# A change to a kernel

A Trainium2 kernel in raw Bass for eight cores. Each change is traced through the code before it is run; then its result is given, and at the end why.

## The inputs

From the reference program:

~~~python
D_MODEL = 1024
BATCH = 16
SEQ = 256
DEPTH = 4
DEC_BATCH = 8
DEC_SEQ = 1024
PAST_LEN = 256
GRID_W = 64
N_HEADS = 8
N_KV_HEADS = 2
HEAD_DIM = 64
GQA_GROUP = N_HEADS // N_KV_HEADS
ATTN_W = N_HEADS * HEAD_DIM
KV_W = N_KV_HEADS * HEAD_DIM
POOL_WINDOWS = (2, 4, 8, 16)
N_POOL_GROUPS = 4
POOL_W = D_MODEL // 2
POOL_GROUP_W = POOL_W // N_POOL_GROUPS
MIX_W = ATTN_W + POOL_W
IN_W = ATTN_W + 2 * KV_W + POOL_W
D_FF = 2816
CONV_W = 3
WINDOW = 128
BLOCK = 128
ROPE_BASE = 10000.0
LN_EPS = 1e-5
DEEPNORM_ALPHA = (2 * DEPTH) ** 0.25
DEEPNORM_BETA = (8 * DEPTH) ** -0.25
ATTN_SCALE = HEAD_DIM ** -0.5
NEG_INF = -1e30
def setup_inputs(seed: int = 0) -> dict:
    key = jax.random.key(seed)
    ks = jax.random.split(key, 24)
    f32 = jnp.float32
    def nrm(k, shape, scale):
        return jax.random.normal(k, shape, f32) * scale
    x_prompt = nrm(ks[0], (BATCH, SEQ, D_MODEL), 1.0)
    x_sample = nrm(ks[1], (DEC_BATCH, DEC_SEQ, D_MODEL), 1.0)
    cache_k = nrm(ks[2], (DEC_BATCH, DEPTH, PAST_LEN, N_KV_HEADS, HEAD_DIM), 1.0)
    cache_v = nrm(ks[3], (DEC_BATCH, DEPTH, PAST_LEN, N_KV_HEADS, HEAD_DIM), DEEPNORM_BETA)
    c = nrm(ks[4], (DEC_BATCH, D_MODEL), 1.0)
    c_ctx = nrm(ks[5], (D_MODEL,), 1.0)
    w_mod = nrm(ks[6], (DEPTH, D_MODEL, 6 * D_MODEL), 0.5 * D_MODEL ** -0.5)
    b_mod = nrm(ks[7], (DEPTH, 6 * D_MODEL), 0.01)
    cols = jnp.arange(IN_W)
    v_cols = (cols >= ATTN_W + KV_W) & (cols < ATTN_W + 2 * KV_W)
    w_in = nrm(ks[8], (DEPTH, D_MODEL, IN_W), D_MODEL ** -0.5) * jnp.where(v_cols, DEEPNORM_BETA, 1.0)
    attn_sink = nrm(ks[9], (DEPTH, N_HEADS), 0.5)
    w_pool = nrm(ks[10], (DEPTH, N_POOL_GROUPS, POOL_GROUP_W, POOL_GROUP_W), POOL_GROUP_W ** -0.5)
    pool_scale = 1.0 + nrm(ks[11], (DEPTH, POOL_W), 0.1)
    w_out = nrm(ks[12], (DEPTH, MIX_W, D_MODEL), DEEPNORM_BETA * MIX_W ** -0.5)
    ln1_g = 1.0 + nrm(ks[13], (DEPTH, D_MODEL), 0.05)
    ln1_b = nrm(ks[14], (DEPTH, D_MODEL), 0.02)
    w_up = nrm(ks[15], (DEPTH, D_MODEL, 2 * D_FF), D_MODEL ** -0.5)
    conv_w = jnp.array([0.0, 1.0, 0.0], f32)[None, :, None] + nrm(ks[16], (DEPTH, CONV_W, 2 * D_FF), 0.3)
    conv_b = nrm(ks[17], (DEPTH, 2 * D_FF), 0.02)
    w_down = nrm(ks[18], (DEPTH, D_FF, D_MODEL), DEEPNORM_BETA * D_FF ** -0.5)
    ln2_g = 1.0 + nrm(ks[19], (DEPTH, D_MODEL), 0.05)
    ln2_b = nrm(ks[20], (DEPTH, D_MODEL), 0.02)
    return {'x_prompt': x_prompt, 'x_sample': x_sample, 'cache_k': cache_k, 'cache_v': cache_v,
            'c': c, 'c_ctx': c_ctx, 'w_mod': w_mod, 'b_mod': b_mod, 'w_in': w_in,
            'attn_sink': attn_sink, 'w_pool': w_pool, 'pool_scale': pool_scale, 'w_out': w_out,
            'ln1_g': ln1_g, 'ln1_b': ln1_b, 'w_up': w_up, 'conv_w': conv_w, 'conv_b': conv_b,
            'w_down': w_down, 'ln2_g': ln2_g, 'ln2_b': ln2_b}
~~~

## The kernel

This version passes the check below. Parts that the changes do not touch are left out, as marked.

~~~python
from contextlib import ExitStack
import numpy as np
import concourse.bass as bass
import concourse.mybir as mybir
from concourse.bass_utils import run_bass_kernel_spmd
F32 = mybir.dt.float32
BF16 = mybir.dt.bfloat16
AF = mybir.ActivationFunctionType
ALU = mybir.AluOpType
DEPTH = 4
D = 1024
NTOK = 1536
ALPHA = (2 * DEPTH) ** 0.25
EPSP = 1e-5 / (ALPHA * ALPHA)
# ... lines 15 to 17 left out
HALF_PAIRS = (14, 8)
V_BMOD = 0
V_PSC = 192
V_LN1G = 208
V_LN1B = 240
V_LN2G = 272
V_LN2B = 304
V_CW = 336
V_CB = 864
V_COND = 1040
V_ROWS = 1152
K_A1, K_B1, K_G1P, K_G2P, K_A2, K_B2, K_OP1, K_OP2 = range(8)
# ... lines 30 to 35 left out
    def up(self, key, by=1):
        self.n += by
        self.at[key] = self.n
        return self.h, by
class Dry:
    def then_inc(self, h, by):
        return self
    def matmul(self, *a, **k):
        return self
# ... lines 45 to 51 left out
    def wait_ge(self, sem, key):
        if not self.real:
            return
        v = sem.at[key]
        if v > self.met.get(sem.name, 0):
            self.met[sem.name] = v
            self.op.wait_ge(sem.h, v)
def seg(name):
    return (0, 512, 2, 256, 0) if name == 'P' else (512, 1024, 1, 1024, 1)
def skewed(units, nst, reverse=True):
# ... lines 62 to 68 left out
class Plan:
    def __init__(self):
        self.fills = []
        self.at = {}
# ... lines 73 to 78 stand in the diff
        for pc in range(4):
            self.fill(('mod', 0, pc), pinned)
        self.x0 = [self.slot() for _ in range(9 + 12)]
        self.mods = {}
        for pc in range(4):
            self.mods[0, pc] = self.slot()
            self.used(('mod', 0, pc))
# ... lines 86 to 92 stand in the diff
            prev[i] = key
        self.pool = [x for _, x in sorted(todo, key=lambda x: x[0])]
    def used(self, *keys):
        self.pos += 1
        for key in keys:
            self.done[key] = self.pos
    def fill(self, key, pinned):
        while True:
            i = self.ringn % NS
            self.ringn += 1
            if i not in pinned:
                break
        self.at[key] = i
        self.fills.append((key, i))
        return i
    def slot(self):
# ... lines 109 to 123 stand in the diff
                self.fill(('mod', 0, c), pinned)
# ... lines 125 to 134 stand in the diff
        units, acc = [], 0
        qb = [(b * 256 + q * 128, [('P', b * 2 + kb, None) for kb in range(2)]) for b in range(2) for q in range(2)]
        for i in range(8):
# ... lines 138 to 142 left out
        for q0, kbl in qb:
            for kvh in range(2):
                groups = [kbl[g:g + 2] for g in range(0, len(kbl), 2)]
                for gi, grp in enumerate(groups):
                    units.append((q0, kvh, grp, gi == 0, gi == len(groups) - 1, acc % 4))
                acc += 1
# ... lines 149 to 175 stand in the diff
                    for dc in (2 * dcp, 2 * dcp + 1):
                        for sg in 'PS':
                            up.append((hf, 'down', dc, dcp, sg, self.slot()))
                            self.used(('dn1', l, dcp))
                if l + 1 < DEPTH:
# ... lines 181 to 186 left out
        while l + 1 < DEPTH and npc < 12:
            self.fill(('mod', l + 1, npc), pinned)
            self.mods[l + 1, npc] = self.slot()
            up.append((1, 'mod', npc))
            self.done['mod', l + 1, npc] = self.pos
            npc += 1
# ... lines 193 to 200 stand in the diff
    x_in = dt("x_in", [NTOK, D], F32, kind="ExternalInput").ap()
    ck = dt("ck", [DEPTH, 256, 128], F32, kind="ExternalInput").ap()
    cv = dt("cv", [DEPTH, 256, 128], F32, kind="ExternalInput").ap()
    vecpack = dt("vecpack", [V_ROWS, 128], F32, kind="ExternalInput").ap()
    sink_d = dt("sink", [DEPTH, 8], F32, kind="ExternalInput").ap()
# ... lines 206 to 220 left out
    plan = Plan()
    st = ExitStack()
    with st:
        def sb(n, s, d):
            return st.enter_context(nc.sbuf_tensor(n, s, d))
        xT = sb("xT", [128, 8, NTOK], F32)
        hT = sb("hT", [128, 8, NTOK], BF16)
        vecs = sb("vecs", [128, V_ROWS], F32)
# ... lines 229 to 231 left out
        ident32 = sb("ident32", [128, 128], F32)
        identb = sb("identb", [128, 128], BF16)
        ones = sb("ones", [128, 128], BF16)
# ... lines 235 to 241 left out
        sinkL = [sb("sinkL%d" % i, [33, 128], BF16) for i in range(2)]
        scT = sb("scT", [128, 8, 2], BF16)
        modsT = [sb("modsT%d" % i, [128, 2, 48], F32) for i in range(2)]
        coef = sb("coef", [128, 2, 12, 2, 8], F32)
        ring = [sb("ring%d" % i, [128, 4096], BF16) for i in range(NS)]
# ... lines 247 to 252 stand in the diff
        U = sb("U", [128, UW], F32)
        ps = st.enter_context(nc.psum_tensor("ps", [128, 8, 512], F32))
        cur = [0]
# ... lines 256 to 265 left out
        qT = carve(3072, BF16, (4, NTOK))
# ... lines 267 to 269 left out
        kcT = carve(128, BF16)
        vcb = carve(256, BF16, (2, 256))
        p32 = carve(1040, F32)
        sA = carve(1040, F32)
        sB = carve(1040, F32)
        dTt = [carve(512, BF16) for _ in range(2)]
# ... lines 276 to 282 stand in the diff
        mT = carve(14 * 768, BF16, (14, NTOK))
        taS = [carve(1024, F32) for _ in range(2)]
# ... lines 285 to 291 stand in the diff
                 'ring0', 'ring1', 'ring2', 'ring3', 'ring4', 'wpool0', 'wpool1', 'cache', 'snk', 'kvo', 'yo0', 'yo1',
                 'sinkx', 'sinkd', 'vones', 'kctr', 'kcT', 'vcb', 'proj', 'evict', 'rot', 'rope', 'win', 'pads', 'poolmm',
                 'poolT', 'score', 'prob', 'pv', 'rcpd', 'rcpa', 'attn', 'outmm', 'resid', 'ysq', 'stat', 'mean',
                 'var', 'rstd', 'sub', 'norm', 'hA', 'hD', 'xaff', 'upmm', 'tap1', 'conv', 'silu', 'gated', 'downmm',
# ... lines 296 to 316 left out
        def cf(par, kind, cond, c):
            return coef[:, par, kind, cond, c:c + 1]
        def vcol(c):
            return vecs[:, c:c + 1]
        def rw(key, a=8):
# ... lines 322 to 324 left out
        def wd2(l, dq):
            return ring[plan.at['dn2', l, dq]][:, 0:8 * 512].rearrange("p (a b) -> p a b", a=8)
        def ring_free(key):
            kind, l = key[0], key[1]
# ... lines 329 to 337 stand in the diff
                return S.outmm, (l, 1, 2, 3 if key[2] == 0 else 7)
            if kind == 'up':
                return S.upmm, (l, key[2] + 1, 'S', 'g')
# ... lines 341 to 343 left out
        def sync_program(e):
            e.op.dma_start(ident32[:], ident_d).then_inc(*S.const.up(0, 16))
# ... lines 346 to 356 left out
            for l in range(DEPTH):
# ... lines 358 to 360 left out
                e.op.dma_start(cstage[:, 0, :, :], ck[l].rearrange("(b p) d -> p b d", p=128)).then_inc(*S.cache.up((l, 'k'), 16))
                e.op.dma_start(cstage[:, 1, :, :], cv[l].rearrange("(b p) d -> p b d", p=128)).then_inc(*S.cache.up(l, 16))
                e.op.dma_start(sink8[:], sink_d[l:l + 1, :]).then_inc(*S.snk.up(l, 16))
                e.wait_ge(S.evict, (l, 'kvp', 0, 'P'))
                for b in range(2):
                    e.op.dma_start(nk_out[b, l].rearrange("(k p) d -> p k d", p=128), kvst[:, 2 * b:2 * b + 2, 0:128]).then_inc(*S.kvo.up((l, b, 'k'), 16))
                    e.op.dma_start(nv_out[b, l].rearrange("(k p) d -> p k d", p=128), kvst[:, 2 * b:2 * b + 2, 128:256]).then_inc(*S.kvo.up((l, b), 16))
# ... lines 368 to 373 left out
        def gpsimd_program(e):
            e.op.dma_start(identb[:], ident_d).then_inc(*S.constb.up(0, 16))
            e.op.dma_start(maskb[:].rearrange("p a b -> p (a b)"), masks_d).then_inc(*S.constb.up('all', 16))
            def load(key, i, prev):
# ... lines 378 to 385 left out
                if kind == 'mod':
                    pc = key[2]
# ... lines 388 to 402 left out
                elif kind == 'up':
                    jA = key[2]
                    e.op.dma_start(rw(key)[:, :, 0:256], w_up[l, :, jA * 128:(jA + 2) * 128].rearrange("(k p) n -> p k n", p=128)).then_inc(*full.up(key, 16))
                    e.op.dma_start(rw(key)[:, :, 256:512], w_up[l, :, 2816 + jA * 128:2816 + (jA + 2) * 128].rearrange("(k p) n -> p k n", p=128)).then_inc(*full.up(key, 16))
# ... lines 407 to 409 left out
                else:
                    dq = key[2]
                    e.op.dma_start(wd2(l, dq), w_down[l, 14 * 128:22 * 128, dq * 512:(dq + 1) * 512].rearrange("(k p) n -> p k n", p=128)).then_inc(*full.up(key, 16))
            def gate(l, j, sg):
                c0, n, _, _, _ = seg(sg)
                ta, tg = gate_buffers(j, sg)
                e.wait_ge(S.silu, (l, j, sg))
                e.wait_ge(S.conv, (l, j, sg, 'a', 2))
# ... lines 418 to 426 stand in the diff
            held = {b: () for b in range(8)}
            def claim(banks, *freed):
                for b in banks:
                    for sem, key in held[b]:
                        e.wait_ge(sem, key)
                    held[b] = freed
            def two(s):
                return (2 * s, 2 * s + 1)
            def ringed(key):
                e.wait_ge(ringsem[plan.at[key]], key)
            def mods(l, pc):
# ... lines 438 to 445 left out
                m.then_inc(*S.modmm.up((l, pc)))
# ... lines 447 to 452 left out
            def hrhs(k, a, b):
                return hT[:, k, a:b]
            def h_ready(l, sg):
                if l == 0:
# ... lines 457 to 478 stand in the diff
                        elif kind == 'k':
                            claim(two(s), (S.evict, (l, 'k', 0, sg)))
                            ringed(('wkv', l))
                            feat(s, sg, [wkv[:, kk, 0:128] for kk in range(8)], hrhs).then_inc(*S.proj.up((l, 'k', 0, sg)))
                        elif kind == 'p':
                            claim(two(s), (S.evict, (l, 'p', c, sg)))
                            ringed(('wpp', l))
                            feat(s, sg, [wpp[:, kk, c * 128:(c + 1) * 128] for kk in range(8)], hrhs).then_inc(*S.proj.up((l, 'p', c, sg)))
                        elif kind == 'vs':
# ... lines 488 to 493 left out
                            m.then_inc(*S.proj.up((l, 'vs', 0, 'S')))
                        else:
# ... lines 496 to 501 left out
                            m.then_inc(*S.proj.up((l, 'kvp', 0, 'P')))
                    elif k == 3 and kind == 'p':
# ... lines 504 to 506 left out
                        e.wait_ge(S.win, (l, c, sg, 'd'))
# ... lines 508 to 510 left out
                    elif k == 3:
                        claim(two(s), (S.rope, (l, kind, c, 1, 1)))
                        e.wait_ge(S.const, 'all')
                        e.wait_ge(S.evict, (l, kind, c, 'S'))
# ... lines 515 to 517 left out
            def stage_b(l):
                e.wait_ge(S.constb, 'all')
                for k, n, (un, (q0, kvh, grp, first, last, acc)) in plan.B[l]:
                    h0 = kvh * 64
                    sl = 2 + un % 2
# ... lines 523 to 529 stand in the diff
                            for c in range(4):
                                e.wait_ge(S.rope, (l, 'q', c, 1, 2))
                            e.wait_ge(S.rope, (l, 'k', 0, 1, 2))
                            e.wait_ge(S.kcT, l)
# ... lines 534 to 540 left out
                    elif k == 1 and kind != 'mod':
                        if first:
# ... lines 543 to 545 left out
                            e.wait_ge(S.evict, (l, 'kvp', 0, 'P') if q0 < 512 else (l, 'vs', 0, 'S'))
# ... lines 547 to 553 left out
            def proj_ln(l, which, lhs, nk, rhs, ready):
                n = 0
                for tb in range(3):
                    c0 = tb * 512
                    sb0 = 0 if tb % 2 == 0 else 2
# ... lines 559 to 580 left out
            def store(tb):
                for tbk in range(4 * tb, 4 * tb + 4):
                    s = 2 + tbk % 2
                    claim(two(s), (S.outcp, tbk))
                    e.wait_ge(S.xaff, (DEPTH - 1, 2, tb, 7))
# ... lines 586 to 588 left out
            def stage_c(l):
                def ready(tb, dc):
# ... lines 591 to 594 left out
                    last = 384 if tb == 0 else (512 + 384 if tb == 1 else 1408)
                    e.wait_ge(S.attn, (l, last, 1))
# ... lines 597 to 599 left out
            def stage_u(l):
                for item in plan.U[l]:
                    if item[1] == 'mod':
                        mods(l + 1, item[2])
                    elif item[1] == 'tile':
                        _, _, j, jA, jm, sg, (s, s2) = item
                        jj = j - jA
                        wu = rw(('up', l, jA))
                        la = [wu[:, k, jj * 128:(jj + 1) * 128] for k in range(8)]
# ... lines 609 to 616 stand in the diff
                                m = e.op.matmul(ps[:, 2 * s, :], la[k], hT[:, k, 0:512], k == 0, k == 7)
                            m.then_inc(*S.upmm.up((l, j, sg, 'a')))
                            claim((2 * s + 1,), (S.conv, (l, j, sg, 'g', 2)))
# ... lines 620 to 627 left out
                    else:
# ... lines 629 to 631 left out
                        e.wait_ge(S.gated, (l, 13, sg))
# ... lines 633 to 635 left out
            def stage_d(l):
                def ready(tb, dc):
                    ringed(('dn2', l, dc // 4))
                    e.wait_ge(S.gated, (l, 21, 'P' if tb == 0 else 'S'))
# ... lines 640 to 643 left out
            for t in range(9):
# ... lines 645 to 647 left out
                e.op.transpose(ps[:, 2 * s, 0:128], xs[t % 2][:, 0:128], ident32[:]).then_inc(*S.intr.up(('v', t)))
# ... lines 649 to 655 left out
            e.wait_ge(S.ones, 'all')
# ... lines 657 to 664 left out
        def scalar_program(e):
            def stage_a(l):
                e.wait_ge(S.snk, l)
# ... lines 668 to 678 stand in the diff
                    elif k == 1 and kind != 'mod':
                        s = slot[kind, c, sg]
                        e.wait_ge(S.proj, (l, kind, c, sg))
                        if kind in 'qk' and sg == 'S':
                            if (l, kind, c) != (l, 'k', 0):
                                e.wait_ge(S.rope, (l, 'k', 0, 1, 2) if c == 0 else (l, 'q', c - 1, 1, 2))
# ... lines 685 to 691 stand in the diff
                            c0, n, nseq, L, _ = seg(sg)
                            e.wait_ge(S.pads, (l, c, sg))
                            LP = L + 16
                            e.op.copy(p32[:, 0:nseq * LP].rearrange("p (a b) -> p a b", a=nseq)[:, :, 8:8 + L],
                                   flat(s)[:, 0:n].rearrange("p (a b) -> p a b", a=nseq)).then_inc(*S.evict.up((l, kind, c, sg)))
                        elif kind == 'vs':
                            pv8 = flat(s).rearrange("p (a b) -> p a b", a=8)
                            e.wait_ge(S.vones, (l, 0))
                            e.op.copy(Vb[:, 4:12, 0:64], pv8[:, :, 0:64])
# ... lines 701 to 707 stand in the diff
                    elif kind == 'p':
                        c0, n, _, _, _ = seg(sg)
# ... lines 710 to 715 stand in the diff
                        sl = 2 + un % 2
                        e.wait_ge(S.score, (l, un))
                        if un >= 3:
                            e.wait_ge(S.pv, (l, un - 3))
                        e.op.activation(PT[un % 3][:, 0:ng, :], ps[:, 2 * sl:2 * sl + ng, :], AF.Exp, scale=SCALE).then_inc(*S.prob.up((l, un)))
                    elif k == 3 and last and kvh == 1:
# ... lines 722 to 724 left out
                        e.op.activation(rcp[1][0:64, :], ps[0:64, acc, :], AF.Ln).then_inc(*S.rcpa.up((l, q0, 'ln')))
                        e.wait_ge(S.rcpa, (l, q0, 'ln'))
                        e.op.activation(rcp[1][0:64, :], rcp[1][0:64, :], AF.Exp, scale=-1.0).then_inc(*S.rcpa.up((l, q0)))
            def head(l, which, tb):
                sb0 = 0 if tb % 2 == 0 else 2
                e.wait_ge(S.stat, (l, which, tb, 7))
                if tb:
# ... lines 732 to 757 stand in the diff
                    for dc in range(8):
                        xv = xT[:, dc, tb * 512:(tb + 1) * 512]
                        e.wait_ge(S.resid, (l, which, tb, dc))
# ... lines 761 to 765 left out
                        e.op.activation(ysq[dc % 2][:], xv, AF.Square).then_inc(*S.ysq.up((l, which, tb, dc)))
# ... lines 767 to 777 left out
            def store(tb):
                for tbk in range(4 * tb, 4 * tb + 4):
# ... lines 780 to 782 left out
                    e.op.copy(taS[tbk % 2], flat(2 + tbk % 2)).then_inc(*S.outcp.up(tbk))
            def stage_u(l):
                def silu(j, sg):
                    n = seg(sg)[1]
# ... lines 787 to 793 stand in the diff
                        silu(*late)
                        late = None
                    if item[1] != 'tile':
                        continue
# ... lines 798 to 806 stand in the diff
                    if sg == 'S':
                        silu(*late)
                    e.wait_ge(S.upmm, (l, j, sg, 'g'))
                    e.op.activation(tg[:, 0:n], ps[:, 2 * s + 1, :] if sg == 'P' else flat(s2), AF.Identity,
                                    bias=vcol(V_CB + l * 44 + 22 + j), scale=vcol(V_CW + (l * 3 + 1) * 44 + 22 + j)).then_inc(*S.tap1.up((l, j, sg, 'g')))
# ... lines 812 to 815 left out
            for t in range(9):
                e.wait_ge(S.intr, ('v', t))
                e.op.copy(vecs[:, t * 128:(t + 1) * 128], ps[:, 2 * plan.x0[t], 0:128]).then_inc(*S.vecs.up(t))
            e.wait_ge(S.vecs, 8)
            for c in range(2):
                e.op.activation(scT[:, :, c], vecs[:, V_COND + 8 * c:V_COND + 8 * c + 8], AF.Silu).then_inc(*S.scT.up(c))
            for tb in range(12):
                e.wait_ge(S.intr, ('x', tb))
                e.op.copy(xT[:, :, tb * 128:(tb + 1) * 128], flat(plan.x0[9 + tb]).rearrange("p (c t) -> p c t", c=8)).then_inc(*S.xin.up(tb))
            e.wait_ge(S.coef, 'start')
            e.wait_ge(S.xin, 11)
            for sg in 'PS':
                c0, n, _, _, cond = seg(sg)
                for c in range(8):
                    e.op.activation(hT[:, c, c0:c0 + n], xT[:, c, c0:c0 + n], AF.Identity, bias=cf(0, K_B1, cond, c), scale=cf(0, K_A1, cond, c)).then_inc(*S.h0.up(sg if c == 7 else (sg, c)))
# ... lines 831 to 836 left out
        def vector_program(e):
            def mods(l, pc):
# ... lines 839 to 862 left out
                    e.op.tensor_tensor(coef[:, par, K_B2, c, :], coef[:, par, K_B2, c, :], modsT[par][:, c, 24:32], ALU.add).then_inc(*S.coef.up(('mid', l) if c else ('m0', l)))
            def coef_next(l):
# ... lines 865 to 868 left out
                for c in range(2):
                    e.op.tensor_scalar(coef[:, par, K_OP1, c, :], modsT[par][:, c, 8:16], 1.0, None, ALU.add).then_inc(*S.coef.up(('o1', l, c)))
                    e.wait_ge(S.coef, ('o1', l, c))
                    e.op.tensor_tensor(coef[:, par, K_A1, c, :], coef[:, par, K_OP1, c, :], g2, ALU.mult)
                    e.op.tensor_tensor(coef[:, par, K_B1, c, :], coef[:, par, K_OP1, c, :], b2, ALU.mult).then_inc(*S.coef.up(('b1', l, c)))
                    e.wait_ge(S.coef, ('b1', l, c))
                    e.op.tensor_tensor(coef[:, par, K_B1, c, :], coef[:, par, K_B1, c, :], modsT[par][:, c, 0:8], ALU.add).then_inc(*S.coef.up(('next', l) if c else ('n0', l)))
            def rope(l, kind, c, s):
                dst = kT[:, 512:1536] if kind == 'k' else qT[:, c, 512:1536]
                e.wait_ge(S.const, 'all')
                e.wait_ge(S.evict, (l, kind, c, 'S'))
                e.wait_ge(S.rot, (l, kind, c))
                for h in range(2):
# ... lines 882 to 884 left out
                    e.op.tensor_tensor(t1, q32[h], ropeC[:, cs], ALU.mult).then_inc(*S.rope.up((l, kind, c, h, 0)))
                    e.wait_ge(S.rope, (l, kind, c, h, 0))
                    e.op.tensor_tensor(q32[h], ps[:, 2 * s + h, :], ropeS[:, cs], ALU.mult).then_inc(*S.rope.up((l, kind, c, h, 1)))
                    e.wait_ge(S.rope, (l, kind, c, h, 1))
                    e.op.tensor_tensor(dst[:, cs], t1, q32[h], ALU.add).then_inc(*S.rope.up((l, kind, c, h, 2)))
            def window(l, g, sg):
# ... lines 891 to 895 left out
                    return buf[:, 0:nseq * LP].rearrange("p (a b) -> p a b", a=nseq)[:, :, lo:hi]
                e.wait_ge(S.evict, (l, 'p', g, sg))
                e.wait_ge(S.const, 'all')
# ... lines 899 to 906 stand in the diff
                lo, hi, sh = 1, LP, 1
                for _ in range(g):
                    e.wait_ge(S.win, (l, g, sg, step))
                    step += 1
                    e.op.tensor_tensor(pv(dst, lo + sh, hi - sh), pv(src, lo + 2 * sh, hi), pv(src, lo, hi - 2 * sh), ALU.add).then_inc(*S.win.up((l, g, sg, step)))
# ... lines 912 to 916 left out
                e.wait_ge(S.win, (l, g, sg, step))
                e.op.tensor_tensor(pv(src, 8, 8 + hw), pv(src, 8, 8 + hw), ev[:, :, 0:hw], ALU.mult).then_inc(*S.win.up((l, g, sg, 'e0')))
                e.wait_ge(S.win, (l, g, sg, 'e0'))
                if hw > 1:
                    ev2 = ecf[:, eb + 16:eb + 16 + nseq * 8].rearrange("p (a b) -> p a b", a=nseq)
                    e.op.tensor_tensor(pv(src, 8 + L - hw + 1, 8 + L), pv(src, 8 + L - hw + 1, 8 + L), ev2[:, :, 0:hw - 1], ALU.mult).then_inc(*S.win.up((l, g, sg, 'e1')))
                    e.wait_ge(S.win, (l, g, sg, 'e1'))
# ... lines 924 to 926 left out
                e.op.scalar_tensor_tensor(dTt[di][:, 0:n].rearrange("p (a b) -> p a b", a=nseq), pv(src, 8, 8 + L), 1.0 / w, pv(p32, 8, 8 + L), ALU.mult, ALU.subtract).then_inc(*S.win.up((l, g, sg, 'd')))
            def pads(l, g, sg, prev):
# ... lines 929 to 931 left out
                if prev:
                    e.wait_ge(S.win, prev)
                e.op.memset(pv[:, :, 0:8], 0.0)
                e.op.memset(pv[:, :, LP - 8:LP], 0.0).then_inc(*S.pads.up((l, g, sg)))
            def stage_a(l):
# ... lines 937 to 945 left out
                e.wait_ge(S.ones, 'all')
# ... lines 947 to 950 left out
                e.wait_ge(S.cache, l)
                e.op.tensor_copy(vcb[:, :, 0:64], cstage[:, 1, :, 0:64])
                e.op.tensor_copy(vcb[:, :, 192:256], cstage[:, 1, :, 64:128]).then_inc(*S.vcb.up(l))
                prev = None
# ... lines 955 to 960 stand in the diff
                        prev = (l, c, sg, 'd')
                    elif k == 3 and kind in 'qk':
                        rope(l, kind, c, s)
            def stage_b(l):
                for k, n, (un, (q0, kvh, grp, first, last, acc)) in plan.B[l]:
                    if k == 3 and last:
                        h0 = kvh * 64
                        s0 = 64 - h0
                        if kvh == 0:
# ... lines 970 to 972 left out
                            e.op.reciprocal(rcp[0][s0:s0 + 64, :], ps[s0:s0 + 64, acc, :]).then_inc(*S.rcpd.up((l, q0)))
                            e.wait_ge(S.rcpd, (l, q0))
                        else:
                            e.wait_ge(S.rcpa, (l, q0))
                        e.op.tensor_tensor(hT[h0:h0 + 64, 0:4, q0:q0 + 128], ps[h0:h0 + 64, acc, :].rearrange("p (a b) -> p a b", a=4),
                                        rcp[kvh][s0:s0 + 64, :].rearrange("p (a b) -> p a b", a=4), ALU.mult).then_inc(*S.attn.up((l, q0, kvh)))
# ... lines 979 to 1001 stand in the diff
                if which == 2 and l + 1 < DEPTH:
                    e.wait_ge(S.coef, ('next', l))
                for tb in range(3):
                    cond = 0 if tb == 0 else 1
                    for dc in range(8):
                        xv = xT[:, dc, tb * 512:(tb + 1) * 512]
                        e.wait_ge(S.outmm, (l, which, tb, dc))
                        if which == 2:
                            e.wait_ge(S.half, (l, dc, 'P' if tb == 0 else 'S'))
                        elif l:
                            e.wait_ge(S.xaff, (l - 1, 2, tb, dc))
                        else:
# ... lines 1014 to 1023 stand in the diff
                for item in plan.U[l]:
                    if item[1] == 'mod':
                        mods(l + 1, item[2])
                    elif item[1] == 'tile':
# ... lines 1028 to 1034 left out
                        for ag, src, buf, ch in srcs:
# ... lines 1036 to 1039 left out
                            e.op.scalar_tensor_tensor(tv[:, :, 1:L], sv[:, :, 0:L - 1], vcol(cw), tv[:, :, 1:L], ALU.mult, ALU.add).then_inc(*S.conv.up((l, j, sg, ag, 1)))
                            e.wait_ge(S.conv, (l, j, sg, ag, 1))
                            e.op.scalar_tensor_tensor(tv[:, :, 0:L - 1], sv[:, :, 1:L], vcol(cw + 88), tv[:, :, 0:L - 1], ALU.mult, ALU.add).then_inc(*S.conv.up((l, j, sg, ag, 2)))
                    else:
                        _, _, dc, dcp, sg, s = item
                        c0, n, _, _, cond = seg(sg)
                        e.wait_ge(S.downmm, (l, dc, sg))
                        for tb in ((0,) if sg == 'P' else (1, 2)):
                            e.wait_ge(S.xaff, (l, 1, tb, dc))
                        xv = xT[:, dc, c0:c0 + n]
                        e.op.scalar_tensor_tensor(xv, flat(s)[:, 0:n], cf(l % 2, K_G2P, cond, dc), xv, ALU.mult, ALU.add).then_inc(*S.half.up((l, dc, sg)))
# ... lines 1051 to 1056 stand in the diff
            e.wait_ge(S.ones, ('z', 1))
            for kvh in range(2):
                e.op.memset(sinkL[kvh][:, (1 - kvh) * 64:(2 - kvh) * 64], 1.0).then_inc(*S.ones.up('all' if kvh else ('o', 0)))
            for pc in range(4):
# ... lines 1061 to 1091 left out
def _constants():
# ... lines 1093 to 1098 left out
    S = np.zeros((128, 1024), np.float32)
    for p in range(128):
        d = p % 64
        pos = row if d < 32 else col
# ... lines 1103 to 1105 left out
        S[p] = np.sin(ang)
# ... lines 1107 to 1134 left out
    C, S, R, ident, masks, ecf = _constants()
# ... lines 1136 to 1177 left out
~~~

## The check

Each version is built for the chip and then run in the instruction-level simulator with its race detector on. The run must end, and the outputs must be finite and agree with the reference within bounds. A version can fail by a data race, a semaphore race, a deadlock, NaN or inf, wrong values, a read of memory that it has not written, or a refusal by the build. The simulator fills memory that was never written with NaN and refuses most reads of bytes that still belong to an earlier tile.

## Change 1, to the kernel above

~~~diff
--- before.py
+++ after.py
@@ -73,6 +73,7 @@
         self.pos = 0
         self.done = {}
         self.gates = []
+        self.affines = []
         self.ringn = 0
         self.slotn = 0
         pinned = set()
@@ -86,7 +87,7 @@
         self.A, self.kc, self.B, self.U = [], [], [], []
         for l in range(DEPTH):
             self.layer(l, pinned)
-        todo = [(p, ('gate', g)) for p, g in self.gates]
+        todo = [(p, ('gate', g)) for p, g in self.gates] + [(p, ('affine', a)) for p, a in self.affines]
         prev = {}
         for n, (key, i) in enumerate(self.fills):
             todo.append((self.done[prev[i]] + 0.6 if i in prev else -1, ('load', (key, i, prev.get(i)))))
@@ -109,15 +110,14 @@
         self.slotn += 1
         return (self.slotn - 1) % 4
     def layer(self, l, pinned):
-        self.kc.append(self.slot())
         pin = {self.fill((n, l), pinned) for n in ('wq', 'wkv', 'wpp')}
         pinned |= pin
-        units = [('k', 0, 'S'), ('p', 0, 'S'), ('q', 0, 'S'), ('p', 0, 'P'), ('q', 1, 'S'), ('p', 1, 'S'), ('q', 2, 'S'),
-                 ('p', 1, 'P'), ('q', 3, 'S'), ('p', 2, 'S'), ('q', 0, 'P'), ('p', 2, 'P'), ('q', 1, 'P'), ('p', 3, 'S'),
-                 ('q', 2, 'P'), ('p', 3, 'P'), ('q', 3, 'P'), ('k', 0, 'P'), ('vs', 0, 'S'), ('kvp', 0, 'P')]
+        units = [('q', 0, 'P'), ('q', 1, 'P'), ('k', 0, 'P'), ('kvp', 0, 'P'),
+                 ('k', 0, 'S'), ('p', 0, 'S'), ('q', 0, 'S'), ('p', 0, 'P'), ('kc', 0, ''), ('q', 1, 'S'), ('p', 1, 'S'), ('q', 2, 'S'),
+                 ('p', 1, 'P'), ('q', 3, 'S'), ('p', 2, 'S'), ('p', 2, 'P'), ('p', 3, 'S'), ('p', 3, 'P'), ('vs', 0, 'S')]
         if l == 0:
             for i, pc in enumerate(range(4, 12)):
-                units.insert(3 + 2 * i, ('mod', pc, ''))
+                units.insert(5 + 2 * i, ('mod', pc, ''))
         seq = []
         for k, n, (kind, c, sg) in skewed(units, 4):
             if k == 0 and kind == 'mod':
@@ -125,10 +125,13 @@
                 self.mods[0, c] = self.slot()
                 self.used(('mod', 0, c))
                 seq.append((kind, c, sg, 0, None))
+            elif k == 0 and kind == 'kc':
+                self.kc.append(self.slot())
+                seq.append((kind, c, sg, 0, None))
             elif k == 0 or (k == 3 and (kind == 'p' or (kind in 'qk' and sg == 'S'))):
                 seq.append((kind, c, sg, k, self.slot()))
-                self.used(*((n, l) for n, u in (('wq', ('q', 3, 'P')), ('wpp', ('p', 3, 'P')), ('wkv', ('kvp', 0, 'P'))) if k == 0 and u == (kind, c, sg)))
-            elif k == 1 and kind != 'mod':
+                self.used(*((n, l) for n, u in (('wq', ('q', 3, 'S')), ('wpp', ('p', 3, 'P')), ('wkv', ('vs', 0, 'S'))) if k == 0 and u == (kind, c, sg)))
+            elif k == 1 and kind not in ('mod', 'kc'):
                 seq.append((kind, c, sg, k, None))
         self.A.append(seq)
         pinned -= pin
@@ -149,27 +152,30 @@
         self.B.append(skewed(list(enumerate(units)), 4, reverse=False))
         for h in range(2):
             self.fill(('wo', l, h), pinned)
-        for h in range(2):
-            self.used(('wo', l, h))
+        self.layer_norm(l, 1, [('wo', l, h) for h in range(2)])
         up, npc, j0 = [], 0, 0
         for hf in range(2):
-            for jp in range(HALF_PAIRS[hf] // 2):
-                jA = j0 + 2 * jp
-                self.fill(('up', l, jA), pinned)
-                for j in (jA, jA + 1):
-                    sl = (self.slot(), None)
-                    up.append((hf, 'tile', j, jA, j - j0, 'P', sl))
-                    self.used()
-                    self.gates.append((self.pos + 1.5, (l, j, 'P')))
-                    up.append((hf, 'tile', j, jA, j - j0, 'S', (self.slot(), self.slot())))
-                    self.used(('up', l, jA))
-                    self.gates.append((self.pos + 1.5, (l, j, 'S')))
-                if l + 1 < DEPTH and npc < 12:
-                    self.fill(('mod', l + 1, npc), pinned)
-                    self.mods[l + 1, npc] = self.slot()
-                    up.append((hf, 'mod', npc))
-                    self.done['mod', l + 1, npc] = self.pos
-                    npc += 1
+            first = 2 if hf == 0 else 1
+            groups = [list(range(first))] + [[jp] for jp in range(first, HALF_PAIRS[hf] // 2)]
+            for group in groups:
+                for jp in group:
+                    self.fill(('up', l, j0 + 2 * jp), pinned)
+                order = [(jp, i, sg) for jp in group for i in range(2) for sg in 'PS']
+                if len(group) > 1:
+                    order = sorted(order, key=lambda x: x[2])
+                for jp, i, sg in order:
+                    jA = j0 + 2 * jp
+                    j = jA + i
+                    up.append((hf, 'tile', j, jA, j - j0, sg, (self.slot(), None) if sg == 'P' else (self.slot(), self.slot())))
+                    self.used(*([('up', l, jA)] if (i, sg) == (1, 'S') else []))
+                    self.gates.append((self.pos + 1.5, (l, j, sg)))
+                for jp in group:
+                    if l + 1 < DEPTH and npc < 12:
+                        self.fill(('mod', l + 1, npc), pinned)
+                        self.mods[l + 1, npc] = self.slot()
+                        up.append((hf, 'mod', npc))
+                        self.done['mod', l + 1, npc] = self.pos
+                        npc += 1
             if hf == 0:
                 for dcp in range(4):
                     self.fill(('dn1', l, dcp), pinned)
@@ -193,8 +199,16 @@
         for dq in range(2):
             self.fill(('dn2', l, dq), pinned)
         self.U.append(up)
-        for dq in range(2):
-            self.used(('dn2', l, dq))
+        self.layer_norm(l, 2, [('dn2', l, dq) for dq in range(2)])
+    def layer_norm(self, l, which, keys):
+        for tb in range(3):
+            if tb == 2:
+                for key in keys:
+                    self.used(key)
+            for c in range(8):
+                if tb < 2:
+                    self.used()
+                self.affines.append((self.pos + (0.1 if tb < 2 else 0.7), (l, which, tb, c)))
 def build_program():
     nc = bass.Bass("TRN2", target_bir_lowering=False)
     dt = nc.dram_tensor
@@ -247,6 +261,7 @@
         wpool = [sb("wpool%d" % i, [128, 4, 128], BF16) for i in range(2)]
         lnm = sb("lnm", [128, 512], F32)
         lnq = sb("lnq", [128, 512], F32)
+        epst = sb("epst", [128, 1], F32)
         ybf = [sb("ybf%d" % i, [128, 512], BF16) for i in range(2)]
         ysq = [sb("ysq%d" % i, [128, 512], BF16) for i in range(2)]
         UW = 16128
@@ -276,7 +291,7 @@
         q32 = [carve(512, F32) for _ in range(2)]
         t1 = carve(512, F32)
         PT = [carve(512, BF16, (2, 512)) for _ in range(3)]
-        kvst = sA[:, 0:1024].rearrange("p (a b) -> p a b", a=4)
+        kvst = U[:, cur[0] - 1536:cur[0] - 512].rearrange("p (a b) -> p a b", a=4)
         cstage = sB[:, 0:512].rearrange("p (a b c) -> p a b c", a=2, b=2)
         rcp = [lnm, lnq]
         cur[0] = 0
@@ -285,7 +300,13 @@
         tgS = [carve(1024, F32) for _ in range(2)]
         taP, tgP = carve(512, F32), carve(512, F32)
         def gate_buffers(j, sg):
-            return (taP, tgP) if sg == 'P' else (taS[j % 2], tgS[j % 2])
+            if sg == 'P' and j not in (1, 3):
+                return taP, tgP
+            return taS[j % 2], tgS[j % 2]
+        def gated_before(j, sg):
+            if sg == 'P':
+                return (None if j < 2 else j - 2 if j < 5 else j - 1), 'P'
+            return (None, 'S') if j == 0 else (3, 'P') if j == 1 else (j - 2, 'S')
         cur[0] = 0
         xs = [carve(1024, F32) for _ in range(2)]
         names = ('const', 'constb', 'ones', 'xs0', 'xs1', 'intr', 'vecs', 'xin', 'scT', 'modmm', 'mods', 'coef', 'h0',
@@ -329,9 +350,9 @@
             if kind == 'mod':
                 return S.modmm, (l, key[2])
             if kind == 'wq':
-                return S.proj, (l, 'q', 3, 'P')
+                return S.proj, (l, 'q', 3, 'S')
             if kind == 'wkv':
-                return S.proj, (l, 'kvp', 0, 'P')
+                return S.proj, (l, 'vs', 0, 'S')
             if kind == 'wpp':
                 return S.proj, (l, 'p', 3, 'P')
             if kind == 'wo':
@@ -418,9 +439,19 @@
                 if j >= 14:
                     e.wait_ge(S.downmm, (l, 7, sg))
                 e.op.tensor_tensor(mT[:, j if j < 14 else j - 14, c0:c0 + n], ta[:, 0:n], tg[:, 0:n], ALU.mult).then_inc(*S.gated.up((l, j, sg)))
+            def affine(l, which, tb, c):
+                g, b = (V_LN1G, V_LN1B) if which == 1 else (V_LN2G, V_LN2B)
+                xv = xT[:, c, tb * 512:(tb + 1) * 512]
+                e.wait_ge(S.vecs, 8)
+                e.wait_ge(S.norm, (l, which, tb, c))
+                if not (which == 2 and l == DEPTH - 1):
+                    e.wait_ge(S.hA, (l, which, tb, c))
+                e.op.tensor_scalar(xv, xv, vcol(g + l * 8 + c), vcol(b + l * 8 + c), ALU.mult, ALU.add).then_inc(*S.xaff.up((l, which, tb, c)))
             for what, args in plan.pool:
                 if what == 'load':
                     load(*args)
+                elif what == 'affine':
+                    affine(*args)
                 else:
                     gate(*args)
         def tensor_program(e):
@@ -457,22 +488,29 @@
                     e.wait_ge(S.h0, sg)
                 else:
                     for tb in ((0,) if sg == 'P' else (1, 2)):
-                        e.wait_ge(S.hA, (l - 1, 2, tb, 6))
-                        e.wait_ge(S.hD, (l - 1, 2, tb, 7))
+                        e.wait_ge(S.hA, (l - 1, 2, tb, 7))
             def stage_a(l):
-                s = plan.kc[l]
-                claim(two(s), (S.kcT, l))
-                e.wait_ge(S.cache, l)
-                for b in range(2):
-                    m = e.op.transpose(ps[:, 2 * s, b * 128:(b + 1) * 128], cstage[:, 0, b, :], ident32[:])
-                m.then_inc(*S.kctr.up(l))
                 wq, wkv, wpp = rw(('wq', l)), rw(('wkv', l)), rw(('wpp', l))
                 for kind, c, sg, k, s in plan.A[l]:
                     if kind == 'mod':
                         mods(0, c)
+                    elif kind == 'kc':
+                        s = plan.kc[l]
+                        claim(two(s), (S.kcT, l))
+                        e.wait_ge(S.cache, l)
+                        for b in range(2):
+                            m = e.op.transpose(ps[:, 2 * s, b * 128:(b + 1) * 128], cstage[:, 0, b, :], ident32[:])
+                        m.then_inc(*S.kctr.up(l))
                     elif k == 0:
                         h_ready(l, sg)
-                        if kind == 'q':
+                        if kind == 'q' and sg == 'P':
+                            claim(two(s), (S.evict, (l, 'q', c, sg)))
+                            ringed(('wq', l))
+                            for b in range(2):
+                                for kk in range(8):
+                                    m = e.op.matmul(ps[:, 2 * s + b, :], wq[:, kk, (2 * c + b) * 128:(2 * c + b + 1) * 128], hT[:, kk, 0:512], kk == 0, kk == 7)
+                            m.then_inc(*S.proj.up((l, 'q', c, sg)))
+                        elif kind == 'q':
                             claim(two(s), (S.evict, (l, 'q', c, sg)))
                             ringed(('wq', l))
                             feat(s, sg, [wq[:, kk, c * 128:(c + 1) * 128] for kk in range(8)], hrhs).then_inc(*S.proj.up((l, 'q', c, sg)))
@@ -523,7 +561,7 @@
                     if k == 0:
                         claim(tuple(2 * sl + j for j in range(len(grp))), (S.prob, (l, un)))
                         if q0 < 512:
-                            for c in range(4):
+                            for c in range(2):
                                 e.wait_ge(S.evict, (l, 'q', c, 'P'))
                             e.wait_ge(S.evict, (l, 'k', 0, 'P'))
                         else:
@@ -609,8 +647,7 @@
                         lg = [wu[:, k, 256 + jj * 128:256 + (jj + 1) * 128] for k in range(8)]
                         ringed(('up', l, jA))
                         for tb in ((0,) if sg == 'P' else (1, 2)):
-                            e.wait_ge(S.hA, (l, 1, tb, 6))
-                            e.wait_ge(S.hD, (l, 1, tb, 7))
+                            e.wait_ge(S.hA, (l, 1, tb, 7))
                         if sg == 'P':
                             claim((2 * s,), (S.conv, (l, j, sg, 'a', 2)))
                             for k in range(8):
@@ -668,11 +705,13 @@
                 if l:
                     e.wait_ge(S.sinkd, (l - 1, 'l8'))
                 e.op.activation(sinkf8[:], sink8[:], AF.Exp).then_inc(*S.sinkx.up(l))
-                e.wait_ge(S.kctr, l)
-                e.op.copy(kcT, ps[:, 2 * plan.kc[l], 0:256]).then_inc(*S.kcT.up(l))
                 slot = {}
                 for kind, c, sg, k, s in plan.A[l]:
                     if kind == 'mod':
+                        continue
+                    if kind == 'kc':
+                        e.wait_ge(S.kctr, l)
+                        e.op.copy(kcT, ps[:, 2 * plan.kc[l], 0:256]).then_inc(*S.kcT.up(l))
                         continue
                     if k == 0:
                         slot[kind, c, sg] = s
@@ -685,7 +724,7 @@
                             e.op.copy(q32[0], ps[:, 2 * s, :])
                             e.op.copy(q32[1], ps[:, 2 * s + 1, :]).then_inc(*S.evict.up((l, kind, c, sg)))
                         elif kind == 'q':
-                            e.op.copy(qT[:, c, 0:512], ps[:, 2 * s, :]).then_inc(*S.evict.up((l, kind, c, sg)))
+                            e.op.copy(qT[:, 2 * c:2 * c + 2, 0:512], ps[:, 2 * s:2 * s + 2, :]).then_inc(*S.evict.up((l, kind, c, sg)))
                         elif kind == 'k':
                             e.op.copy(kT[:, 0:512], ps[:, 2 * s, :]).then_inc(*S.evict.up((l, kind, c, sg)))
                         elif kind == 'p':
@@ -701,7 +740,6 @@
                             e.op.copy(Vb[:, 4:12, 192:256], pv8[:, :, 64:128]).then_inc(*S.evict.up((l, kind, c, sg)))
                         else:
                             pv4 = flat(s).rearrange("p (a b) -> p a b", a=4)
-                            e.wait_ge(S.win, (l, 3, 'P', 'd'))
                             e.op.copy(kvst, pv4)
                             e.op.copy(Vb[:, 0:4, 0:64], pv4[:, :, 128:192])
                             e.op.copy(Vb[:, 0:4, 192:256], pv4[:, :, 192:256]).then_inc(*S.evict.up((l, kind, c, sg)))
@@ -710,6 +748,7 @@
                         e.wait_ge(S.poolmm, (l, c, sg))
                         e.op.activation(poolT[:, c, c0:c0 + n], flat(s)[:, 0:n], AF.Identity, scale=vcol(V_PSC + l * 4 + c)).then_inc(*S.poolT.up((l, c, sg)))
             def stage_b(l):
+                e.wait_ge(S.kvo, (l, 1))
                 for k, n, (un, (q0, kvh, grp, first, last, acc)) in plan.B[l]:
                     if k == 1:
                         ng = len(grp)
@@ -732,26 +771,22 @@
                     e.wait_ge(S.norm, (l, which, tb - 1, 7))
                 elif which == 1:
                     e.wait_ge(S.attn, (l, 1408, 1))
-                e.op.activation(lnm[:], ps[:, sb0, :], AF.Identity, scale=1.0 / D).then_inc(*S.mean.up((l, which, tb)))
-                e.wait_ge(S.var, (l, which, tb, 'eps'))
-                e.op.activation(lnq[:], lnq[:], AF.Ln).then_inc(*S.rstd.up((l, which, tb, 'ln')))
+                e.op.activation(lnm[:], ps[:, sb0, :], AF.Identity, scale=1.0 / D).then_inc(*S.mean.up((l, which, tb, 'm')))
+                e.op.activation(lnq[:], ps[:, sb0, :], AF.Square, scale=1.0 / D).then_inc(*S.mean.up((l, which, tb)))
+                e.wait_ge(S.ones, 'eps')
+                e.wait_ge(S.var, (l, which, tb))
+                e.op.activation(lnq[:], lnq[:], AF.Ln, bias=epst[:]).then_inc(*S.rstd.up((l, which, tb, 'ln')))
                 e.wait_ge(S.rstd, (l, which, tb, 'ln'))
                 e.op.activation(lnq[:], lnq[:], AF.Exp, scale=-0.5).then_inc(*S.rstd.up((l, which, tb)))
             def tail(l, which, tb, c):
                 cond = 0 if tb == 0 else 1
-                xv = xT[:, c, tb * 512:(tb + 1) * 512]
-                last = which == 2 and l == DEPTH - 1
-                if which == 1:
-                    g, b, kA, kB, cpar = V_LN1G + l * 8, V_LN1B + l * 8, K_A2, K_B2, l % 2
-                else:
-                    g, b, kA, kB, cpar = V_LN2G + l * 8, V_LN2B + l * 8, K_A1, K_B1, (l + 1) % 2
+                if which == 2 and l == DEPTH - 1:
+                    return
+                kA, kB, cpar = (K_A2, K_B2, l % 2) if which == 1 else (K_A1, K_B1, (l + 1) % 2)
                 e.wait_ge(S.norm, (l, which, tb, c))
-                if not last and c % 2 == 0:
-                    e.wait_ge(S.coef, ('mid', l) if which == 1 else ('next', l))
-                    e.op.activation(hT[:, c, tb * 512:(tb + 1) * 512], xv, AF.Identity, bias=cf(cpar, kB, cond, c), scale=cf(cpar, kA, cond, c)).then_inc(*S.hA.up((l, which, tb, c)))
-                if not last and c % 2 == 1:
-                    e.wait_ge(S.hD, (l, which, tb, c))
-                e.op.activation(xv, xv, AF.Identity, bias=vcol(b + c), scale=vcol(g + c)).then_inc(*S.xaff.up((l, which, tb, c)))
+                e.wait_ge(S.coef, ('mid', l) if which == 1 else ('next', l))
+                e.op.activation(hT[:, c, tb * 512:(tb + 1) * 512], xT[:, c, tb * 512:(tb + 1) * 512], AF.Identity,
+                                bias=cf(cpar, kB, cond, c), scale=cf(cpar, kA, cond, c)).then_inc(*S.hA.up((l, which, tb, c)))
             def proj_ln(l, which):
                 last = which == 2 and l == DEPTH - 1
                 for tb in range(3):
@@ -787,7 +822,6 @@
                     tg = gate_buffers(j, sg)[1]
                     e.wait_ge(S.conv, (l, j, sg, 'g', 2))
                     e.op.activation(tg[:, 0:n], tg[:, 0:n], AF.Silu).then_inc(*S.silu.up((l, j, sg)))
-                e.wait_ge(S.kvo, (l, 1))
                 late = None
                 for item in plan.U[l]:
                     if item[1] == 'down' and late:
@@ -798,9 +832,9 @@
                     _, _, j, jA, jm, sg, (s, s2) = item
                     n = seg(sg)[1]
                     ta, tg = gate_buffers(j, sg)
-                    before = j - 1 if sg == 'P' else j - 2
-                    if before >= 0:
-                        e.wait_ge(S.gated, (l, before, sg))
+                    before, kind = gated_before(j, sg)
+                    if before is not None:
+                        e.wait_ge(S.gated, (l, before, kind))
                     e.wait_ge(S.upmm, (l, j, sg, 'a'))
                     e.op.activation(ta[:, 0:n], ps[:, 2 * s, :] if sg == 'P' else flat(s), AF.Identity,
                                     bias=vcol(V_CB + l * 44 + j), scale=vcol(V_CW + (l * 3 + 1) * 44 + j)).then_inc(*S.tap1.up((l, j, sg, 'a')))
@@ -899,8 +933,6 @@
                 if g == 0 and sg == 'S':
                     e.wait_ge(S.vcb, l)
                     e.wait_ge(S.kctr, l)
-                    if l:
-                        e.wait_ge(S.kvo, (l - 1, 1))
                 e.op.tensor_tensor(pv(sA, 1, LP), pv(p32, 1, LP), pv(p32, 0, LP - 1), ALU.add).then_inc(*S.win.up((l, g, sg, 0)))
                 step = 0
                 src, dst = sA, sB
@@ -955,6 +987,8 @@
                 for kind, c, sg, k, s in plan.A[l]:
                     if kind == 'mod':
                         mods(0, c)
+                    elif kind == 'kc':
+                        continue
                     elif k == 1 and kind == 'p':
                         pads(l, c, sg, prev)
                         window(l, c, sg)
@@ -979,23 +1013,23 @@
             def head(l, which, tb):
                 sb0 = 0 if tb % 2 == 0 else 2
                 e.wait_ge(S.mean, (l, which, tb))
-                e.op.tensor_tensor(lnq[:], lnm[:], lnm[:], ALU.mult).then_inc(*S.var.up((l, which, tb, 'm2')))
-                e.wait_ge(S.var, (l, which, tb, 'm2'))
                 e.op.scalar_tensor_tensor(lnq[:], ps[:, sb0 + 1, :], 1.0 / D, lnq[:], ALU.mult, ALU.subtract).then_inc(*S.var.up((l, which, tb)))
-                e.wait_ge(S.var, (l, which, tb))
-                e.op.tensor_scalar(lnq[:], lnq[:], EPSP, None, ALU.add).then_inc(*S.var.up((l, which, tb, 'eps')))
-            def tail(l, which, tb, c):
-                cond = 0 if tb == 0 else 1
+            def centre(l, which, tb, c):
                 xv = xT[:, c, tb * 512:(tb + 1) * 512]
-                kA, kB, cpar = (K_A2, K_B2, l % 2) if which == 1 else (K_A1, K_B1, (l + 1) % 2)
                 e.wait_ge(S.ysq, (l, which, tb, c))
                 e.op.tensor_tensor(xv, xv, lnm[:], ALU.subtract).then_inc(*S.sub.up((l, which, tb, c)))
+            def normalise(l, which, tb, c):
+                xv = xT[:, c, tb * 512:(tb + 1) * 512]
                 e.wait_ge(S.rstd, (l, which, tb))
                 e.wait_ge(S.sub, (l, which, tb, c))
                 e.op.tensor_tensor(xv, xv, lnq[:], ALU.mult).then_inc(*S.norm.up((l, which, tb, c)))
-                if not (which == 2 and l == DEPTH - 1) and c % 2 == 1:
-                    e.wait_ge(S.norm, (l, which, tb, c))
-                    e.op.tensor_scalar(hT[:, c, tb * 512:(tb + 1) * 512], xv, cf(cpar, kA, cond, c), cf(cpar, kB, cond, c), ALU.mult, ALU.add).then_inc(*S.hD.up((l, which, tb, c)))
+            def tail(l, which, tb, c):
+                if c == 0:
+                    head(l, which, tb)
+                    centre(l, which, tb, 0)
+                if c < 7:
+                    centre(l, which, tb, c + 1)
+                normalise(l, which, tb, c)
             def proj_ln(l, which):
                 par = l % 2
                 e.wait_ge(S.coef, ('mid', l))
@@ -1014,10 +1048,7 @@
                             e.wait_ge(S.h0, 'S')
                         e.op.scalar_tensor_tensor(xv, ps[:, 4 + (tb * 8 + dc) % 4, :], cf(par, K_G1P if which == 1 else K_G2P, cond, dc), xv, ALU.mult, ALU.add).then_inc(*S.resid.up((l, which, tb, dc)))
                         if tb:
-                            if dc == 0:
-                                head(l, which, tb - 1)
                             tail(l, which, tb - 1, dc)
-                head(l, which, 2)
                 for c in range(8):
                     tail(l, which, 2, c)
             def stage_u(l):
@@ -1051,6 +1082,7 @@
                 if l + 1 < DEPTH:
                     coef_next(l)
             e.op.memset(ones[:], 1.0).then_inc(*S.ones.up(0))
+            e.op.memset(epst[:], EPSP).then_inc(*S.ones.up('eps'))
             e.op.memset(sinkhl[:], 0.0).then_inc(*S.ones.up(1))
             for kvh in range(2):
                 e.op.memset(sinkL[kvh][:], 0.0).then_inc(*S.ones.up(('z', kvh)))
~~~

### Trace

1. Hunks in order.
 - Plan: `affines` join the Pool's todo list beside gates and loads. `layer` takes units in a new order: P units first, two q P units for four, and the cache transpose as unit `('kc', 0, '')` with its slot taken inside the loop. The wq and wkv last users become `('q', 3, 'S')` and `('vs', 0, 'S')`. Up tiles are grouped two pairs first. `layer_norm` adds positions.
 - Buffers: `epst` [128,1]; `kvst` moves from `sA` to U words `cur-1536` to `cur-512`; `gate_buffers` and `gated_before` lend taS/tgS to P tiles 1 and 3.
 - Pool: `affine` writes xT and raises `xaff`. PE: kc transposes inside the loop, q P fills two banks, `hD` waits become `hA ... 7`.
 - ACT: kcT copy inside the loop, q P evicts two banks, kvp drops its `win` wait, `stage_b` waits on `kvo`, LN head squares the mean and adds `epst` as bias, tail writes all of hT.
 - DVE: window drops the `kvo` wait, skips kc, and LN is split into head, centre and normalise; `epst` memset.

2. ring_free against the new order. The last q unit in the list is `('q', 3, 'S')`, the last p is `('p', 3, 'P')`, and the last wkv user is `('vs', 0, 'S')`, after k P, kvp and k S. Both `used` and `ring_free` name these same units. Consistent.

3. q P. PE writes `ps[:, 2 * s + b, :]` for b = 0, 1 from weight columns `(2*c+b)*128`; c = 0 gives chunks 0 and 1, c = 1 gives 2 and 3. Each bank gets its own start flag at kk == 0, one 512-column matmul per bank. ACT copies `ps[:, 2*s:2*s+2, :]` to `qT[:, 2*c:2*c+2, 0:512]`, shapes [128,2,512] both. Stage B waits for `range(2)`, the only keys that now exist. Closed.

4. kvst. After PT's three carves of 512 words, `cur-1536` is the start of PT[0] and `cur-512` the end of PT[1]: 1024 fp32 words, 4 by 256. Does ACT write PT while the output DMA still reads? `e.wait_ge(S.kvo, (l, 1))` stands at the head of ACT's stage_b; that value is the total of all the store DMAs so far, so all have landed. Does the next layer's kvp eviction overwrite gate data under the same words? Its projection is queued on PE after stage_d, whose tb 1 waits `gated (l, 21, 'S')`, and PE matmuls complete in program order as the Trainium skill's TensorE page states. Closed.

5. kvp's Vb writes. Formerly `vs` ran first with `e.wait_ge(S.vones, (l, 0))`; now kvp comes earlier and has no such wait. It writes columns 0:64 and 192:256 of blocks 0 to 3. Whether the vones memset covers those columns is in lines left out, so this stays an open possibility of a race only.

6. kc's new place. Who needs kctr? The DVE window has, still:
 `if g == 0 and sg == 'S':` / `e.wait_ge(S.vcb, l)` / `e.wait_ge(S.kctr, l)`.
 This protects cstage, which lies in sB, before the window steps write sB. Formerly PE made the transposes before its whole loop. Now `m.then_inc(*S.kctr.up(l))` is issued only when PE reaches the kc entry of `plan.A[l]`.
 Layer 0 list before the mods: 0 qP0, 1 qP1, 2 kP, 3 kvp, 4 kS, 5 p0S, 6 q0S, 7 p0P, 8 kc, 9 q1S. Mods go in at 5, 7, 9, 11 and so on. After the insert at 5: mod4 at 5, p0S at 6, q0S at 7, p0P at 8, kc at 9. After 7: mod5 at 7, q0S 8, p0P 9, kc 10. After 9: mod6 at 9, p0P 10, kc 11. After 11: mod7 at 11, kc 12. Later inserts fall behind kc.

7. Does PE need the window before it reaches kc? PE's entry for p at k == 3 runs `e.wait_ge(S.win, (l, c, sg, 'd'))`. The body of `skewed` is left out; its use shows units staggered through four stages, with stage k of a unit alongside stage 0 of the unit k places on. p0S at index 6 then has k = 3 at tick 9; kc's k = 0 comes at tick 12. So PE queues the p0S pool matmul ahead of the kc transposes.
 The pool matmul waits `win (0, 0, 'S', 'd')`. On DVE that key is raised by the last op of `window(0, 0, 'S')`, which follows `wait_ge(S.kctr, 0)` on the same in-order queue. kctr 0 is raised only by the PE transposes behind the pool matmul. PE waits for DVE and DVE for PE.

8. Could anything break the ring? `wait_ge` skips only when a larger value of that semaphore was already met by that engine; layer 0 is DVE's first wait on kctr, and nothing else printed raises it. The `win` wait likewise is the first met by PE, since window p0S is the first window. The wait is the semaphore's own value, so another key cannot supply it. For l of 1 or more there are no mods: p0S is 5, its k = 3 is tick 8, kc is index 8 at tick 8; with `reverse=True` the later stage presumably goes first, so the same cycle would recur. Layer 0 does not depend on that tie.

9. Remaining places, briefly. `epst` has its memset with key 'eps', and ACT waits `S.ones, 'eps'` first; bias as a [128,1] SBUF operand is legal. The LN ring: ACT writes lnq as the squared mean and raises `mean`, DVE waits `mean` before `ps - lnq`, and ACT waits `var` before Ln. The DVE instruction has one PSUM input. `affine` on Pool touches only SBUF, waits `norm` and `hA`, so the hT read precedes its overwrite of xT. `gated_before`: tile 1 P uses taS[1], free at first; 1 S waits (3,'P'), the second user of taS[1] in the P-first order, and 2 S waits (0,'S'). Tile 4 P waits 2 P, and 5 P waits 4 P. These agree.

10. Weighing. Step 5 may be a race if the unseen memset covers those columns, but it is unproven. The cycle of steps 6 to 8 stands in layer 0 on every schedule, since both queues are in order and no other increment exists. The later hunks are not reached before it. The forecast is a run that stops with PE at the first pool matmul and DVE at its kctr wait.

Verdict before the run: it deadlocks (chance of passing: 4 in 100).

### Result

The version deadlocked.

~~~text
DeadlockException: Deadlock detected!
simulate(): machine quiescent with 5 timeline(s) still parked — deadlock:
  Core 0: PE waits for DVE, DVE waits for PE.
  Core 0: PE is stuck at I-533 (EventSemaphore, just before kernel.py:547): s_win (Sem135) is 0 and must be >= 3. DVE I-16828 (TensorTensor, kernel.py:936) would add 1, but comes 1 instruction after I-16827, where DVE is stuck; 167 more instructions would add to it.
  Core 0: DVE is stuck at I-16827 (EventSemaphore, just before kernel.py:936): s_kctr (Sem128) is 0 and must be >= 1. PE I-619 (Matmult, kernel.py:502) would add 1, but comes 86 instructions after I-533, where PE is stuck; 3 more instructions would add to it.
  Core 0: ACT is stuck at I-13226 (EventSemaphore, just before kernel.py:749): s_poolmm (Sem137) is 0 and must be >= 1. PE I-535 (Matmult, kernel.py:547) would add 1, but comes 2 instructions after I-533, where PE is stuck; 31 more instructions would add to it.
  Core 0: PL is stuck at I-21066 (EventSemaphore, just before kernel.py:409): s_modmm (Sem109) is 6 and must be >= 7. PE I-569 (Matmult, kernel.py:476) would add 1, but comes 36 instructions after I-533, where PE is stuck; 41 more instructions would add to it.
  Core 0: SP is stuck at I-22538 (EventSemaphore, just before kernel.py:382): s_outmm (Sem145) is 0 and must be >= 48. PE I-1307 (Matmult, kernel.py:613) would add 1, but comes 774 instructions after I-533, where PE is stuck; 191 more instructions would add to it.
~~~

## Trying a fix

Steps 6 to 8 name it: PE I-533 wants s_win 3 before its pool matmul; DVE I-16827 wants s_kctr 1, raised 86 PE instructions later. A repair must queue kc before p0S. Kvp also lost the vones order, likely the race of step 5.

~~~diff
--- before.py
+++ after.py
@@ -114,5 +114,5 @@
         pinned |= pin
         units = [('q', 0, 'P'), ('q', 1, 'P'), ('k', 0, 'P'), ('kvp', 0, 'P'),
-                 ('k', 0, 'S'), ('p', 0, 'S'), ('q', 0, 'S'), ('p', 0, 'P'), ('kc', 0, ''), ('q', 1, 'S'), ('p', 1, 'S'), ('q', 2, 'S'),
+                 ('k', 0, 'S'), ('kc', 0, ''), ('p', 0, 'S'), ('q', 0, 'S'), ('p', 0, 'P'), ('q', 1, 'S'), ('p', 1, 'S'), ('q', 2, 'S'),
                  ('p', 1, 'P'), ('q', 3, 'S'), ('p', 2, 'S'), ('p', 2, 'P'), ('p', 3, 'S'), ('p', 3, 'P'), ('vs', 0, 'S')]
         if l == 0:
@@ -742,4 +742,5 @@
                             pv4 = flat(s).rearrange("p (a b) -> p a b", a=4)
                             e.op.copy(kvst, pv4)
+                            e.wait_ge(S.vones, (l, 0))
                             e.op.copy(Vb[:, 0:4, 0:64], pv4[:, :, 128:192])
                             e.op.copy(Vb[:, 0:4, 192:256], pv4[:, :, 192:256]).then_inc(*S.evict.up((l, kind, c, sg)))
~~~

PE now queues both kc transposes ahead of the p0S projection in every layer, with or without mods, so DVE's kctr wait is met before PE needs `win`. The slot rotation shifts by one unit, and its earlier holders are released by entries already queued. The vones wait rests on left-out lines, likely ahead of the DVE loop. The later hunks for layer norm, affine and gates have not run yet and carry the main risk. Chance of passing: 77 in 100.

The patched version deadlocked.

~~~text
DeadlockException: Deadlock detected!
simulate(): machine quiescent with 5 timeline(s) still parked — deadlock:
  Core 0: DVE waits for PE, PE waits for PL, PL waits for DVE.
  Core 0: DVE is stuck at I-17733 (EventSemaphore, just before kernel.py:1050): s_outmm (Sem145) is 32 and must be >= 33. PE I-3624 (Matmult, kernel.py:613) would add 1, but comes 8 instructions after I-3616, where PE is stuck; 159 more instructions would add to it.
  Core 0: PE is stuck at I-3616 (EventSemaphore, just before kernel.py:613): s_gated (Sem161) is 43 and must be >= 44. PL I-21375 (TensorTensor, kernel.py:441) would add 1, but comes 5 instructions after I-21370, where PL is stuck; 132 more instructions would add to it.
[cut]
~~~

### A second try, on top of the first

The first ring is gone; one that it hid shows. The message, cut before Pool's own line, has DVE at outmm 32 of 33: 24 from norm 1 and 8 from norm 2's tb 0, so it lacks (0, 2, 1, 0). PE needs gated 44, (0, 21, 'S'). Let that tile be at position p. Its gate sorts at p + 1.5, but the change's `layer_norm` raises `pos` once and puts affine (0, 2, 0, 0) at p + 1.1, ahead of it. Pool I-21370, five before gate I-21375, is likely the affine's norm wait; DVE raises that norm only after the residual of tb 1. A repair can put the final gate before the first affine. One more position at the head of `layer_norm` does so in every layer and leaves the gates' spacing alone.

~~~diff
--- before.py
+++ after.py
@@ -202,4 +202,5 @@
         self.layer_norm(l, 2, [('dn2', l, dq) for dq in range(2)])
     def layer_norm(self, l, which, keys):
+        self.used()
         for tb in range(3):
             if tb == 2:
~~~

The first affine of a norm now sorts at p + 2.1, behind the gate at p + 1.5, so Pool can raise gated 44 and release PE, then DVE. Weight loads keep their order: those released at p stay at p + 0.6, and those tied to the norm's own weights move with its affines. Layer 0 has by now run through its up tiles. Later layers, the final stores and possible races in the new buffers remain untested. Chance of passing: 80 in 100.

The patched version passed the check.

The pass confirms the kc move and the extra `self.used()` together; it was not run on a chip. Both cure their cycles and keep the change. The `vones` wait for kvp is a guess at left-out lines, adds order that no run showed to be needed, and was not tested alone. "A repair must queue kc before p0S" is false: kc need only precede p0S's pool matmul, at `k == 3`.

## Why change 1 failed

The moved cache transpose sits behind a wait that depends on it; steps 6 to 8 and the first message give that cycle. The kernel before change 1 has the same `kctr` wait, but its transposes stood at the head of `stage_a`, before the loop.

The second cycle has the same rule, across three queues: Pool's order must not put an op ahead of work that the op's own release needs. The first affine of norm 2, for tb 0, needs `norm`, for which PE must reach tb 1, and PE's tb 1 needs the last gate, on the same Pool queue. Pool's own line of that message is cut, so that Pool stood at this `norm` wait is inferred from the sort keys, from the five instructions to the gate and from the pass. Before the change Pool held only gates and loads, and ACT wrote `xaff`, so no affine could stand before a gate.

A chip would hang too. The rule comes from the code: no queue involved can pass its wait. The Trainium skill's TensorE page allows PE to reorder only by pulling LDWEIGHTS ahead, and its page on debugging hangs lists unsatisfiable waits as a cause.

The trace in hindsight. The trace's forecast was right, and steps 6 to 8 decided it. Two details of step 8 are false, without effect on the verdict. By `if v > self.met.get(sem.name, 0)` a wait is also skipped when an equal value was met. A wait on a count can also be met by the increments of any key; what closes the cycle is that all the printed `win` increments stand behind DVE's stuck wait. Step 3's "one 512-column matmul per bank" is also false: each bank gets eight, for `kk` 0 to 7, which accumulate. Step 9 did not compare the positions of Pool's affines with those of its gates, and so missed the second cycle, which the first try's run then showed. Step 7 rested on the left-out body of `skewed`; the message bears it out. Step 8's "presumably goes first" for the later stage was a guess. `s_modmm` at 6 supports it: four start-up mods plus mod 4 and mod 5, with mod 6, also at tick 9, still behind PE's stuck wait. By that order the tie at tick 8 in later layers would fall the same way; not run. Step 5's doubt about `vones`: in the first run ACT had passed kvp's eviction without the wait, and only the deadlock was reported. The patched version has the wait, so its pass does not show whether kvp would race without it.

To carry over. When a producer is moved into a staggered unit list, or new ops are sorted into an in-order queue, compute the ticks or positions in the list after all inserts, and see that no wait stands ahead of work on its own queue that its release needs, directly or through other engines. A moved producer must come before every wait whose release needs it, and a new op must come after all the work that its own wait needs.
